# A change to a kernel

A Trainium2 kernel in Tile for eight cores. Each change is traced through the code before it is run; then its result is given, and at the end why.

## The inputs

From the reference program:

~~~python
D_MODEL = 1024
BATCH = 1
SEQ = 1024
DEPTH = 1
D_CONV_A = D_MODEL
D_CONV_B = D_MODEL
K_SHORT = 3
K_CONF = 31
D_IN = 3 * D_CONV_A + 2 * D_CONV_B + 2 * D_MODEL
N_GROUPS = 4
EXPERTS_PER_GROUP = 8
N_EXPERTS = N_GROUPS * EXPERTS_PER_GROUP
TOP_K = 2
D_EXPERT = D_MODEL // 2
BLOCK_ROWS = 128
RMS_EPS = 1e-6
LN_EPS = 1e-5
kernel_name = "hybrid_shortconv_conformer_hmoe_block"
_drawn_inputs = setup_float32
def setup_float32(seed: int = 0) -> dict:
    key = jax.random.key(0)
    ks = jax.random.split(key, 24)
    D, L = D_MODEL, DEPTH
    def nrm(k, shape, scale):
        return jax.random.normal(k, shape, jnp.float32) * scale
    return {
        "x": nrm(ks[0], (BATCH, SEQ, D), 1.0),
        "c": nrm(ks[1], (BATCH, D), 1.0),
        "w_ada": nrm(ks[2], (L, D, 6 * D), 0.5 * D ** -0.5),
        "b_ada": nrm(ks[3], (L, 6 * D), 0.02),
        "g_norm1": 1.0 + nrm(ks[4], (L, D), 0.05),
        "w_in": nrm(ks[5], (L, D, D_IN), D ** -0.5),
        "conv_a": nrm(ks[6], (L, K_SHORT, D_CONV_A), K_SHORT ** -0.5),
        "w_a_out": nrm(ks[7], (L, D_CONV_A, D), D_CONV_A ** -0.5),
        "conv_b": nrm(ks[8], (L, K_CONF, D_CONV_B), K_CONF ** -0.5),
        "b_conv_b": nrm(ks[9], (L, D_CONV_B), 0.02),
        "ln_conv_g": 1.0 + nrm(ks[10], (L, D_CONV_B), 0.05),
        "ln_conv_b": nrm(ks[11], (L, D_CONV_B), 0.02),
        "w_b_out": nrm(ks[12], (L, D_CONV_B, D), D_CONV_B ** -0.5),
        "w_o": nrm(ks[13], (L, D, D), D ** -0.5),
        "g_norm2": 1.0 + nrm(ks[14], (L, D), 0.05),
        "w_router_g": nrm(ks[15], (L, D, N_GROUPS), D ** -0.5),
        "b_router_g": nrm(ks[16], (L, N_GROUPS), 0.01),
        "w_router_e": nrm(ks[17], (L, D, N_EXPERTS), D ** -0.5),
        "b_router_e": nrm(ks[18], (L, N_EXPERTS), 0.01),
        "w_gate": nrm(ks[19], (L, N_EXPERTS, D, D_EXPERT), D ** -0.5),
        "w_up": nrm(ks[20], (L, N_EXPERTS, D, D_EXPERT), D ** -0.5),
        "w_down": nrm(ks[21], (L, N_EXPERTS, D_EXPERT, D), D_EXPERT ** -0.5),
        "g_final": 1.0 + nrm(ks[22], (D,), 0.05),
    }
def setup_float32(seed=0):
    import zlib
    import numpy as np
    out = dict(_drawn_inputs(seed))
    spreads = {}
    factors = {'b_conv_b': 8.0,
     'ln_conv_g': 6.513,
     'ln_conv_b': 8.0,
     'g_norm2': 3.245,
     'b_router_g': 8.0,
     'b_router_e': 6.962}
    for name, (base, spread) in spreads.items():
        noise = np.random.default_rng([zlib.crc32(name.encode()), seed]).standard_normal(out[name].shape)
        drawn = base * np.exp(spread * noise) if base else spread * noise
        out[name] = __import__('jax').numpy.asarray(drawn.astype(out[name].dtype))
    for name, factor in factors.items():
        out[name] = (out[name] * factor).astype(out[name].dtype)
    return out
def setup_inputs():
    return {k: jnp.asarray(v).astype(jnp.bfloat16) for k, v in setup_float32(0).items()}
~~~

## The kernel

This version passes the check below. Parts that the changes do not touch are left out, as marked.

~~~python
from concourse import mybir
import concourse.bass as bass
from concourse import masks
from concourse.replica_groups import get_cc_xor_peer_info
BF = mybir.dt.bfloat16
F32 = mybir.dt.float32
F16 = mybir.dt.float16
U32 = mybir.dt.uint32
I32 = mybir.dt.int32
ALU = mybir.AluOpType
ACTF = mybir.ActivationFunctionType
RG = [list(range(8))]
ALL = ("core_a", "core_b", "hbm")
class Pinned:
    def __init__(self, tc, engine):
        self.tc, self.engine = tc, engine
    def __getattr__(self, name):
        call = getattr(self.engine, name)
        def pinned(*a, **k):
            ins = call(*a, **k)
            return ins if ins is None else self.tc.keep_in_program_order(ins)
        return pinned
def input_shard_spec():
    return {
        "conv_a": (None, None, ALL),
        "conv_b": (None, None, ALL),
        "b_conv_b": (None, ALL),
        "w_gate": (None, ALL, None, None),
        "w_up": (None, ALL, None, None),
        "w_down": (None, ALL, None, None),
    }
def kernel(tc, ins, outs):
    nc = tc.nc
    with nc.allow_non_contiguous_dma(reason="small vectors"):
        _body(tc, nc, ins, outs)
def _body(tc, nc, ins, outs):
    from contextlib import ExitStack
    es = ExitStack()
    with es:
        cst = es.enter_context(tc.tile_pool(name="cst", bufs=1))
        wp = es.enter_context(tc.tile_pool(name="wp", bufs=1))
        wk = es.enter_context(tc.tile_pool(name="wk", bufs=1))
        ps = es.enter_context(tc.tile_pool(name="ps", bufs=1, space=bass.MemoryType.PSUM))
        dr = es.enter_context(tc.tile_pool(name="dr", bufs=1, space=bass.MemoryType.DRAM))
        arena = wp.tile([128, 6, 8192], BF, name="arena")
        def big(slot, dt=BF):
            a = arena[:, slot, :]
            return a if dt == BF else a.bitcast(dt)
        def t2(name, shape, dt):
            return wk.tile(shape, dt, name=name, tag="t2", bufs=9)
        def t4(name, shape, dt=F32):
            return wk.tile(shape, dt, name=name, tag="t4", bufs=4)
        def t8(name, shape, dt):
            return wk.tile(shape, dt, name=name, tag="t8", bufs=3)
        def bank(dtype=F32):
            n = 512 if dtype == F32 else 1024
            return ps.tile([128, n], dtype, name="bank", tag="bank", bufs=8)
        V, A, T, G, Q = (Pinned(tc, e) for e in (nc.vector, nc.scalar, nc.tensor, nc.gpsimd, nc.sync))
        queue = []
        def dep(a, b):
            tc.add_manual_dep(a.ins, b.ins.name, mybir.DependencyInfo(mybir.DependencyClass.Sync, mybir.DependencyReason.DATA),
                              reason="pace")
        def bulk(out, in_, window=4, after=None):
            d = Q.dma_start(out=out, in_=in_)
            if after is not None:
                dep(d, after)
            if len(queue) >= window:
                dep(d, queue[-window])
            queue.append(d)
            return d
        ug = wk.tile([128, 1056], F16, name="ug")
        nc.vector.memset(ug[:], 0.0)
        def warm(n):
            p = bank()
            for _ in range(n):
                T.matmul(p[:], idb[:], ug[:, 0:512], start=True, stop=True)
        pid = nc.sync.partition_id()
        vecA = cst.tile([16, 128], BF, name="vecA")
        nc.scalar.dma_start(out=vecA[0:8, :], in_=ins["c"].rearrange("o (k p) -> (o k) p", p=128))
        nc.scalar.dma_start(out=vecA[8:16, :], in_=ins["g_norm1"].rearrange("o (k p) -> (o k) p", p=128))
        cb = cst.tile([8, 512], BF, name="cb")
        nc.vector.memset(cb[:], 0.0)
        cva = cst.tile([28, 128], BF, name="cva")
        nc.scalar.dma_start(out=cb[0:7, :].rearrange("g (s c) -> g s c", s=4), in_=ins["conv_b"][0, 0:28, :].rearrange("(g s) c -> g s c", s=4))
        nc.scalar.dma_start(out=cb[7:8, 0:384].rearrange("g (s c) -> g s c", s=3), in_=ins["conv_b"][0, 28:31, :].rearrange("(g s) c -> g s c", s=3))
        nc.scalar.dma_start(out=cva[0:3, :], in_=ins["conv_a"][0])
        nc.scalar.dma_start(out=cva[3:4, :], in_=ins["b_conv_b"][:])
        nc.gpsimd.dma_start(out=cva[4:12, :], in_=ins["ln_conv_g"].rearrange("o (k p) -> (o k) p", p=128))
        nc.gpsimd.dma_start(out=cva[12:20, :], in_=ins["ln_conv_b"].rearrange("o (k p) -> (o k) p", p=128))
        nc.gpsimd.dma_start(out=cva[20:28, :], in_=ins["g_norm2"].rearrange("o (k p) -> (o k) p", p=128))
        wada1 = t4("wada1", [128, 8, 256], BF)
        w_ada = ins["w_ada"][0].rearrange("(k p) f -> p k f", p=128)
        for q in range(2):
            bulk(wada1[:, 4 * q:4 * q + 4, :], w_ada[:, 4 * q:4 * q + 4, bass.ds(pid * 256, 256)])
        bada1 = cst.tile([2, 256], BF, name="bada1")
        nc.vector.memset(bada1[:], 0.0)
        nc.sync.dma_start(out=bada1[0:1, :], in_=ins["b_ada"][:, bass.ds(pid * 256, 256)])
        xr_t = big(0)
        xr = xr_t.rearrange("p (n d) -> p n d", n=8)
# ... lines 100 to 102 left out
        B_, C_, X_, U_, V_, GA_, GB_ = range(7)
# ... lines 104 to 106 left out
        def load_win(s):
            bulk(win[:, s, :, :], w_in[:, s, :, bass.ds(pid * 128, 128)])
        load_win(V_)
        load_win(U_)
# ... lines 111 to 114 left out
        for q in range(4):
            bulk(wada2[:, 2 * q:2 * q + 2, :], w_ada[:, 2 * q:2 * q + 2, bass.ds(pid * 512 + 2048, 512)])
        bada2 = cst.tile([1, 512], BF, name="bada2")
        nc.sync.dma_start(out=bada2[:], in_=ins["b_ada"][:, bass.ds(pid * 512 + 2048, 512)])
        load_win(GA_)
        load_win(GB_)
        id32 = cst.tile([128, 128], F32, name="id32")
        idb = cst.tile([128, 128], BF, name="idb")
        with tc.high_priority():
            masks.make_identity(nc, id32[:])
            nc.vector.tensor_copy(idb[:], id32[:])
        idh = cst.tile([8, 8], F16, name="idh")
        nc.vector.tensor_copy(idh[:], id32[0:8, 0:8])
        onesb = cst.tile([128, 128], BF, name="onesb")
        nc.vector.memset(onesb[:], 1.0)
        mhalf = cst.tile([128, 8], F32, name="mhalf")
        nc.vector.memset(mhalf[:], -0.5)
        ones1 = cst.tile([1, 2], BF, name="ones1")
        nc.vector.memset(ones1[:], 0.0)
        nc.vector.memset(ones1[:, 0:1], 1.0)
        dum = cst.tile([128, 2], F32, name="dum")
# ... lines 136 to 138 left out
        vTa = cst.tile([128, 16], F32, name="vTa")
        V.tensor_copy(vTa[:], pv[:, 0:16])
        g1T = vTa[:, 8:16]
        scf = cst.tile([128, 8], F32, name="scf")
        A.activation(scf[:], vTa[:, 0:8], ACTF.Silu)
        scb = cst.tile([128, 8, 2], F16, name="scb")
# ... lines 145 to 151 left out
        ss = cst.tile([128, 8], F32, name="ss")
        rst = cst.tile([128, 8], F32, name="rst")
        dgx = wk.tile([128, 8, 128], F16, name="dgx", tag="dgx")
        hT_t = big(2, F16)
        hT = hT_t.rearrange("p (k t) -> p k t", k=8)
        def square(n, eng):
            junk = t2("junk", [128, 1024], BF)
            if eng is A:
                A.activation(junk[:], xr[:, n, :], ACTF.Square, accum_out=ss[:, n:n + 1])
            else:
                V.scalar_tensor_tensor(junk[:], xr[:, n, :], 1.0, xr[:, n, :], ALU.mult, ALU.mult, accum_out=ss[:, n:n + 1])
        def rst_of(a, b):
            V.tensor_scalar(rst[:, a:b], ss[:, a:b], 1.0 / 1024, 1e-6, ALU.mult, ALU.add)
            G.tensor_tensor(rst[:, a:b], rst[:, a:b], mhalf[:, a:b], ALU.pow)
        def dg_of(m, eng):
            if eng is A:
                A.activation(dgx[:, m, :], id32[:], ACTF.Copy, scale=rst[:, m:m + 1])
            else:
                V.tensor_scalar(dgx[:, m, :], id32[:], rst[:, m:m + 1], None, ALU.mult)
        square(0, A)
        mod1 = cst.tile([2, 256], F32, name="mod1")
        V.tensor_copy(mod1[:], pm[0:2, 0:256])
        modr = cst.tile([16, 256], F32, name="modr")
        with tc.collective(replica_groups=RG, shared_outs=[modr[:]], sems=1) as cc:
            inc = cc.remote_dma_broadcast_einops(modr[:], mod1[:], remote_sem=cc.sems[0], repeat="R p f -> S (R p) f")
            square(1, V)
# ... lines 178 to 188 left out
        def xhat(hf, ns, ks, banks):
            for n in ns:
                for k, p in zip(ks, banks):
                    T.matmul(p[:, n * 128:(n + 1) * 128], xr[:, 4 * hf + n, k * 128:(k + 1) * 128], dgx[:, 4 * hf + n, :], start=True, stop=True)
        def modulate(hf, ks, banks):
            for k, p in zip(ks, banks):
                o = hT[:, k, hf * 512:(hf + 1) * 512]
                if k % 2 == 0:
                    V.tensor_scalar(o, p[:], A1[:, k:k + 1], modT[:, k:k + 1], ALU.mult, ALU.add)
                else:
                    A.activation(o, p[:], ACTF.Identity, bias=modT[:, k:k + 1], scale=A1[:, k:k + 1])
        first = [bank() for _ in range(6)]
        xhat(0, range(4), range(6), first)
# ... lines 202 to 204 left out
        mrow = cst.tile([128, 2, 8, 2], F32, name="mrow")
        V.tensor_copy(mrow[:].rearrange("p j r h -> p (j r h)"), pmT[:, 0:32])
        modT_ = cst.tile([128, 8, 2], F32, name="modT")
        V.tensor_tensor(modT_[:].rearrange("p r j -> p j r"), mrow[:, :, :, 0], mrow[:, :, :, 1], ALU.add)
        modT = modT_[:].rearrange("p r j -> p (r j)")
        A1 = cst.tile([128, 8], F32, name="A1")
# ... lines 211 to 219 left out
        xo = cst.tile([128, 1024], BF, name="xo")
# ... lines 221 to 224 left out
        for t, nm in ((wa, "w_a_out"), (wb, "w_b_out"), (wo, "w_o")):
            v = ins[nm][0].rearrange("(k p) f -> p k f", p=128)
            for q in range(4):
                bulk(t[:, 2 * q:2 * q + 2, :], v[:, 2 * q:2 * q + 2, :])
        bulk(xo[:], ins["x"][0][bass.ds(pid * 128, 128), :])
        g2b = cst.tile([128, 1024], BF, name="g2b")
        bulk(g2b[:], ins["g_norm2"][:].to_broadcast([128, 1024]))
        wr = cst.tile([128, 8, 36], BF, name="wr")
        bulk(wr[:, :, 0:4], ins["w_router_g"][0].rearrange("(k p) f -> p k f", p=128))
        bulk(wr[:, :, 4:36], ins["w_router_e"][0].rearrange("(k p) f -> p k f", p=128))
        rb = cst.tile([128, 36], BF, name="rb")
        bulk(rb[:, 0:4], ins["b_router_g"][:].to_broadcast([128, 4]))
        bulk(rb[:, 4:36], ins["b_router_e"][:].to_broadcast([128, 32]))
        triu = cst.tile([128, 128], BF, name="triu")
        nc.gpsimd.affine_select(out=triu[:], in_=onesb[:], pattern=[[1, 128]], base=0, channel_multiplier=-1,
                                compare_op=ALU.is_gt, fill=0.0)
        iof = cst.tile([128, 128], F32, name="iof")
        nc.gpsimd.iota(iof[:], pattern=[[1, 128]], base=0, channel_multiplier=0, allow_small_or_imprecise_dtypes=True)
        thr = cst.tile([128, 8], F32, name="thr")
        nc.gpsimd.iota(thr[:], pattern=[[128, 8]], base=0, channel_multiplier=0, allow_small_or_imprecise_dtypes=True)
        iob = cst.tile([128, 128], BF, name="iob")
        nc.gpsimd.tensor_copy(iob[:], iof[:])
        tok = cst.tile([128, 8, 4], F32, name="tok")
        nc.gpsimd.iota(tok[:], pattern=[[128, 8], [0, 4]], base=0, channel_multiplier=1, allow_small_or_imprecise_dtypes=True)
        row_of = cst.tile([128, 8, 4], F32, name="row_of")
        for q in range(4):
            nc.gpsimd.iota(row_of[32 * q:32 * q + 32], pattern=[[32, 8], [0, 4]], base=256 * q, channel_multiplier=1,
                           allow_small_or_imprecise_dtypes=True)
        same4 = cst.tile([128, 128], F32, name="same4")
        nc.gpsimd.memset(same4[:], 1.0)
        for sign, base in ((1, 0), (-1, 3)):
            v4 = same4[:].rearrange("p (j c) -> p j c", c=4)
            nc.gpsimd.affine_select(out=v4, in_=v4, pattern=[[-4 * sign, 32], [0, 4]], base=base, channel_multiplier=sign,
                                    compare_op=ALU.is_ge, fill=0.0)
        epsc = cst.tile([128, 1], F32, name="epsc")
        nc.vector.memset(epsc[:], 1e-6)
        dump = cst.tile([128, 1], F32, name="dump")
        nc.gpsimd.iota(dump[:], pattern=[[1, 1]], base=1024, channel_multiplier=1, allow_small_or_imprecise_dtypes=True)
        wrf = cst.tile([128, 8, 36], F32, name="wrf")
        wrh = cst.tile([128, 2, 8, 36], BF, name="wrh")
        vals = cst.tile([128, 8, 4, 3], F16, name="vals")
        nc.gpsimd.tensor_copy(vals[:, :, :, 0], tok[:])
        pc = bank(BF)
        for s in range(4):
            for i in range(4):
                nc.tensor.transpose(pc[32 * s:32 * s + 32, 8 * i:8 * i + 8], cb[:, s * 128 + 32 * i:s * 128 + 32 * i + 32],
                                    idb[0:8, 0:8], tile_position=(0, 32 * s))
        nc.tensor.transpose(pc[:, 32:60], cva[:], idb[0:28, 0:28])
        cvT = cst.tile([128, 60], F32, name="cvT")
        nc.vector.tensor_copy(cvT[:], pc[:, 0:60])
        lng, lnb, g2T = cvT[:, 36:44], cvT[:, 44:52], cvT[:, 52:60]
        mask = cst.tile([128, 32], F32, name="mask")
        nc.gpsimd.tensor_tensor(mask[:], id32[:, 0:32], id32[:, 32:64], ALU.add)
        nc.gpsimd.tensor_tensor(mask[:], mask[:], id32[:, 64:96], ALU.add)
        nc.gpsimd.tensor_tensor(mask[:], mask[:], id32[:, 96:128], ALU.add)
        nc.gpsimd.tensor_scalar(mask[:], mask[:], 0.5, None, ALU.mult)
        Wd = cst.tile([128, 32, 32], BF, name="Wd")
        nc.vector.tensor_tensor(Wd[:], mask[:].unsqueeze(1).to_broadcast([128, 32, 32]),
                                cvT[:, 0:32].unsqueeze(2).to_broadcast([128, 32, 32]), ALU.mult)
        diag = cst.tile([128, 3, 128], BF, name="diag")
        for j in range(3):
            nc.vector.tensor_scalar(diag[:, j, :], idb[:], cvT[:, 32 + j:33 + j], None, ALU.mult)
        def zhalf(s, h, eng=nc.tensor):
            p = bank()
            for k in range(8):
                eng.matmul(p[:], win[:, s, k, :], hT[:, k, h * 512:(h + 1) * 512], start=(k == 0), stop=(k == 7))
            return p
        sv = t4("sv", [128, 1024])
        ca = t2("ca", [128, 1024], F16)
        ba = t2("ba", [128, 1024], F16)
        pa = wk.tile([128, 1026], F16, name="pa")
        nc.vector.memset(pa[:], 0.0)
        snd1 = t4("snd1", [128, 8, 2, 128], F16)
        rcv1 = cst.tile([128, 8, 2, 128], F16, name="rcv1")
        def second_half():
            for q in range(2):
                ks = range(4 * q, 4 * q + 4)
                banks = [bank() for _ in ks]
                xhat(1, range(4), ks, banks)
                modulate(1, ks, banks)
        u4 = t8("u4", [128, 4, 1052], F16)
        for h in range(2):
            c = slice(h * 512, (h + 1) * 512)
            z = zhalf(V_, h)
            nc.scalar.activation(sv[:, c], z[:], ACTF.Tanh, scale=0.5)
            z = zhalf(U_, h)
            nc.vector.scalar_tensor_tensor(ug[:, 15 + h * 512:15 + (h + 1) * 512], sv[:, c], 1.0, z[:], ALU.add, ALU.mult)
            if h == 0:
                second_half()
            lo, hi = ((0, 524), (524, 1052))[h]
            for i in range(4):
                for s in range(4):
                    eng = nc.scalar.copy if s == 3 else nc.vector.tensor_copy
                    eng(u4[32 * s:32 * s + 32, i, lo:hi], ug[32 * i:32 * i + 32, lo + s:hi + s])
            z = zhalf(C_, h)
            nc.scalar.copy(ca[:, c], z[:])
            z = zhalf(X_, h)
            nc.vector.tensor_tensor(pa[:, 1 + h * 512:1 + (h + 1) * 512], z[:], ca[:, c], ALU.mult)
            z = zhalf(B_, h)
            nc.scalar.copy(ba[:, c], z[:])
        pm2 = bank()
        for k in range(8):
            nc.tensor.matmul(pm2[0:1, :], scb[:, k, 0:1], wada2[:, k, :], start=(k == 0), stop=(k == 7))
        mod2 = cst.tile([1, 512], F16, name="mod2")
        nc.vector.tensor_tensor(mod2[:], pm2[0:1, :], bada2[:], ALU.add)
        modr2 = cst.tile([8, 512], F16, name="modr2")
        with tc.collective(replica_groups=RG, shared_outs=[modr2[:]], sems=1) as cc:
            inc = cc.remote_dma_broadcast_einops(modr2[:], mod2[:], remote_sem=cc.sems[0], repeat="R p f -> S (R p) f")
            cc.wait_inc(cc.sems[0], inc, acquire=[modr2[:]])
# ... lines 334 to 346 left out
        def a2a(dst, src):
            d = dst[:].rearrange("p r a t -> p r (a t)")
            s = src[:].rearrange("p r a t -> p r (a t)")
            with tc.collective(replica_groups=RG, shared_outs=[dst[:]], sems=1) as cc:
                inc = cc.remote_dma_broadcast_einops(d, s, remote_sem=cc.sems[0], rearrange="R p S f -> S p R f")
                cc.wait_inc(cc.sems[0], inc, acquire=[dst[:]])
# ... lines 353 to 355 left out
        def gate(i, h):
            z = zhalf((GA_, GB_)[i], h, T)
            A.activation(snd2[:, 4 * h:4 * h + 4, i, :], z[:].rearrange("p (s t) -> p s t", s=4), ACTF.Tanh, scale=0.5)
# ... lines 359 to 365 left out
        sh2T = cst.tile([128, 32], F16, name="sh2T")
# ... lines 367 to 372 left out
        cr = cst.tile([128, 36], F32, name="cr")
# ... lines 374 to 379 left out
        st = cst.tile([128, 4], F32, name="st")
# ... lines 381 to 385 left out
        ones32 = cst.tile([128, 128], F32, name="ones32")
# ... lines 387 to 391 left out
        part = dr.tile([1152, 1024], BF, name="part")
        zer = wk.tile([128, 1024], BF, name="zer", tag="dgx")
        nc.vector.memset(zer[:], 0.0)
        gu = [None] * 4
        dn = [None] * 4
        def load_gu(e, half, after=None):
            if half == 0:
                t = big(e)
                gu[e] = [t[:, 4096 * i:4096 * (i + 1)].rearrange("p (k f) -> p k f", k=8) for i in range(2)]
            v = ins[("w_gate", "w_up")[half]][0, e].rearrange("(k p) f -> p k f", p=128)
            for q in range(4):
                bulk(gu[e][half][:, 2 * q:2 * q + 2, :], v[:, 2 * q:2 * q + 2, :], after=after if q == 0 else None)
        def load_dn(e, after=None):
            if e % 2 == 0:
                t = big(4 + e // 2)
                dn[e:e + 2] = [t[:, 4096 * i:4096 * (i + 1)].rearrange("p (k f) -> p k f", k=4) for i in range(2)]
            v = ins["w_down"][0, e].rearrange("(k p) f -> p k f", p=128)
            for r in range(4):
                bulk(dn[e][:, r:r + 1, :], v[:, r:r + 1, :], after=after if r == 0 else None)
# ... lines 411 to 419 left out
        ohs = cst.tile([8, 8, 128], F16, name="ohs")
# ... lines 421 to 423 left out
        A2 = cst.tile([128, 1024], F32, name="A2")
        def row(j):
            p = bank()
            T.matmul(p[:], ohs[:, j, :], modr2[:], start=True, stop=True)
            return p
        def row_copy(dst, j, scale=1.0):
            for h in range(2):
                A.activation(dst[:, h * 512:(h + 1) * 512], row(j + h)[:], ACTF.Copy, scale=scale)
# ... lines 432 to 458 left out
        A2T = cst.tile([128, 8], F32, name="A2T")
# ... lines 460 to 473 left out
        x1 = cst.tile([128, 1024], F32, name="x1")
        ss2 = cst.tile([128, 8], F32, name="ss2")
        y2 = t4("y2", [128, 1024])
        xT = t4("xT", [128, 2, 8, 128], BF)
        pl = bank()
        cols = (slice(0, 512), slice(512, 768), slice(768, 1024))
# ... lines 480 to 484 left out
        def logits(c):
            for k in range(c.start // 128, c.stop // 128):
                for a, b in ((0, 0), (0, 1), (1, 0)):
                    T.matmul(pl[:, 0:36], xT[:, a, k, :], wrh[:, b, k, :], start=(k == 0 and a + b == 0), stop=(k == 7 and a == 1))
        turned = []
        def high(i):
            A.copy(xT[:, 0, turned[i][0], :], turned[i][1])
# ... lines 492 to 504 left out
        def low(i):
            ks, p = turned[i]
            V.tensor_tensor(xT[:, 1, ks, :], p, xT[:, 0, ks, :], ALU.subtract)
            logits(cols[i])
        high(1)
        high(2)
        low(0)
        V.tensor_reduce(ss2[:, 3:4], ss2[:, 0:3], mybir.AxisListType.X, ALU.add)
        V.tensor_scalar(ss2[:, 4:5], ss2[:, 3:4], 1.0 / 1024, 1e-6, ALU.mult, ALU.add)
        G.tensor_tensor(ss2[:, 5:6], ss2[:, 4:5], mhalf[:, 0:1], ALU.pow)
        low(1)
        low(2)
        rs2 = ss2[:, 5:6]
        h2b = t2("h2b", [128, 1024], BF)
        for h in range(2):
            c = slice(h * 512, (h + 1) * 512)
            V.scalar_tensor_tensor(h2b[:, c], y2[:, c], rs2, sh2[:, c], ALU.mult, ALU.add)
        h2all = dr.tile([1024, 1024], BF, name="h2all")
        lg = cst.tile([128, 40], F32, name="lg")
        V.memset(lg[:], -1e30)
        V.scalar_tensor_tensor(lg[:, 0:4], pl[:, 0:4], rs2, cr[:, 0:4], ALU.mult, ALU.add)
        le = cst.tile([128, 32], F32, name="le")
        V.scalar_tensor_tensor(le[:], pl[:, 4:36], rs2, cr[:, 4:36], ALU.mult, ALU.add)
        gm = cst.tile([128, 8], F32, name="gm")
        gi = cst.tile([128, 8], U32, name="gi")
        V.max_with_indices(gm[:], gi[:], lg[:, 0:8])
        r_ = cst.tile([128, 16], F32, name="r_")
        V.tensor_copy(r_[:, 0:1], gi[:, 0:1])
        V.tensor_scalar(r_[:, 1:2], gm[:, 0:1], -1.0, None, ALU.mult)
        ex = cst.tile([128, 4], F32, name="ex")
        A.activation(ex[:], lg[:, 0:4], ACTF.Exp, bias=r_[:, 1:2], accum_out=r_[:, 2:3])
        pen = cst.tile([128, 4], F32, name="pen")
        V.tensor_scalar(pen[:], iof[:, 0:4], r_[:, 0:1], -1e30, ALU.not_equal, ALU.mult)
        V.tensor_tensor(le[:].rearrange("p (g e) -> p g e", g=4), le[:].rearrange("p (g e) -> p g e", g=4),
                                pen[:].unsqueeze(2).to_broadcast([128, 4, 8]), ALU.add)
        em = cst.tile([128, 8], F32, name="em")
        ei = cst.tile([128, 8], U32, name="ei")
        V.max_with_indices(em[:], ei[:], le[:])
        V.tensor_copy(r_[:, 4:6], ei[:, 0:2])
        V.tensor_tensor(r_[:, 6:7], em[:, 1:2], em[:, 0:1], ALU.subtract)
        A.activation(r_[:, 7:8], r_[:, 6:7], ACTF.Exp)
        V.tensor_scalar(r_[:, 8:9], r_[:, 7:8], 1.0, r_[:, 2:3], ALU.add, ALU.mult)
        V.reciprocal(r_[:, 9:10], r_[:, 8:9])
        V.tensor_tensor(r_[:, 10:11], r_[:, 9:10], r_[:, 7:8], ALU.mult)
        A.activation(dum[:, 1:2], r_[:, 7:8], ACTF.Silu)
        w32 = cst.tile([128, 2, 32], F32, name="w32")
        V.tensor_scalar(w32[:, 0, :], iof[:, 0:32], r_[:, 4:5], r_[:, 9:10], ALU.is_equal, ALU.mult)
        V.tensor_scalar(w32[:, 1, :], iof[:, 0:32], r_[:, 5:6], r_[:, 10:11], ALU.is_equal, ALU.mult)
        ws = cst.tile([128, 8, 4], F32, name="ws")
        V.tensor_tensor(ws[:].rearrange("p s e -> p (s e)"), w32[:, 0, :], w32[:, 1, :], ALU.add)
        wl = cst.tile([128, 8, 4], F32, name="wl")
        halves = [h2all[:, 0:512], h2all[:, 512:1024]]
        with tc.collective(replica_groups=RG, shared_outs=[*halves, wl[:]], sems=3) as cc:
            for h in range(2):
                inc = cc.remote_dma_broadcast_einops(halves[h], h2b[:, h * 512:(h + 1) * 512], remote_sem=cc.sems[h], repeat="R p f -> S (R p) f")
# ... lines 560 to 564 left out
        sel = cst.tile([128, 8, 4], BF, name="sel")
        got_wl = nc.vector.tensor_scalar(sel[:], wl[:], 0.0, None, ALU.is_gt)
        load_dn(0, got_wl)
        nsel = cst.tile([128, 32], F32, name="nsel")
        nc.vector.tensor_scalar(nsel[:], wl[:].rearrange("p r e -> p (r e)"), 0.0, 4096.0, ALU.is_le, ALU.mult)
        def ranks(flags, n):
            p = bank()
            nc.tensor.matmul(p[:, 0:8 * n], triu[:], flags[:].rearrange("p r e -> p (r e)"), start=True, stop=False)
            for j in range(7):
                nc.tensor.matmul(p[:, n * (j + 1):8 * n], onesb[:], flags[:, j:j + 1, :].to_broadcast([128, 7 - j, n]), start=False, stop=(j == 6))
            return p
        prk = ranks(sel, 4)
        pcnt = bank()
        for R in range(8):
            nc.tensor.matmul(pcnt[:, 0:4], onesb[:], sel[:, R, :], start=(R == 0), stop=(R == 7))
        rk = cst.tile([128, 8, 4], F32, name="rk")
        nc.vector.tensor_tensor(rk[:].rearrange("p r e -> p (r e)"), prk[:, 0:32], nsel[:], ALU.add)
        rkb = cst.tile([128, 8, 4], BF, name="rkb")
        nc.vector.tensor_copy(rkb[:], rk[:])
        nc.vector.scalar_tensor_tensor(vals[:, :, :, 1], row_of[:], -1024.0, rk[:], ALU.add, ALU.subtract)
        nc.vector.tensor_copy(vals[:, :, :, 2], wl[:])
        over = cst.tile([128, 8], F32, name="over")
        nc.vector.memset(over[:], -1e9)
        V.tensor_scalar(over[:, 0:4], pcnt[:, 0:4], -128.0, None, ALU.add)
        ocnt = cst.tile([128, 34], F32, name="ocnt")
        overi = cst.tile([128, 3], I32, name="overi")
        gix = cst.tile([128, 4], U32, name="gix")
        six = cst.tile([128, 4], U32, name="six")
        wsl = cst.tile([128, 4], F32, name="wsl")
        xe_t = t8("xe", [128, 4, 1024], BF)
        xes = [xe_t[:, e, :] for e in range(4)]
        def slots(rank, val, ix, xe, between=lambda: None, n=128):
            S, pix = t2("S", [128, 8, 128], BF), bank()
            V.tensor_tensor(S[:, :, 0:n], iob[:, 0:n].unsqueeze(1).to_broadcast([128, 8, n]), rank.to_broadcast([128, 8, n]), ALU.is_equal)
            between()
            for R in range(8):
                T.matmul(pix[0:n, 0:3], S[:, R, 0:n], val(R), start=(R == 0), stop=(R == 7))
            gi_, si_, w_ = (t[0:n] for t in ix)
            A.copy(gi_, pix[0:n, 0:1])
            got = nc.gpsimd.indirect_dma_start(out=xe[0:n], out_offset=None, in_=h2all[:], in_offset=bass.IndirectOffsetOnAxis(ap=gi_, axis=0))
            A.activation(si_, pix[0:n, 1:2], ACTF.Identity, bias=dump[0:n, 0:1])
            A.copy(w_, pix[0:n, 2:3])
            return got
        engines = [mybir.EngineType.PE, mybir.EngineType.DVE, mybir.EngineType.Activation, mybir.EngineType.Pool, mybir.EngineType.SP]
        gots = []
        for e in range(4):
            gots.append(slots(rkb[:, :, e:e + 1], lambda R: vals[:, R, e, :], [t[:, e:e + 1] for t in (gix, six, wsl)], xes[e]))
            if e < 3:
                warm(2)
        load_gu(2, 1, gots[0])
        load_dn(1)
        for h in range(2):
            load_gu(3, h)
        load_dn(2)
        load_dn(3)
        gfq = cst.tile([128, 256], BF, name="gfq")
        bulk(gfq[:], ins["g_final"].rearrange("(c f) -> c f", c=4).unsqueeze(0).to_broadcast([32, 4, 256]))
        x1d = dr.tile([128, 1024], F32, name="x1d")
        x1q = t4("x1q", [128, 4, 256])
        bulk(x1d[:], x1[:])
        bulk(x1q[:], x1d[:].rearrange("(q p) (c f) -> (p c) q f", q=4, c=4))
        XT = [t2("xeT", [128, 8, 128], BF) for _ in range(2)]
        def front(xe, xeT, n=128):
            p = bank(BF)
            for k in range(8):
                T.transpose(p[:, k * n:(k + 1) * n], xe[0:n, k * 128:(k + 1) * 128], idb[0:n, 0:n])
            A.copy(xeT[:, :, 0:n], p[:, 0:8 * n].rearrange("p (k t) -> p k t", k=8))
        def mid(w, xeT, n=128):
            pg, pu = bank(), bank()
            sg = t2("sg", [128, 4, 128], F32)
            hh = t2("hh", [128, 4, 128], BF)
            gv, uv = (p[:, 0:4 * n].rearrange("p (j t) -> p j t", j=4) for p in (pg, pu))
            for js in ((0, 1), (2, 3)):
                for half, p in enumerate((gv, uv)):
                    for j in js:
                        for k in range(8):
                            T.matmul(p[:, j, :], w(half, k, j), xeT[:, k, 0:n], start=(k == 0), stop=(k == 7))
                r = slice(js[0], js[1] + 1)
                A.activation(sg[:, r, 0:n], gv[:, r, :], ACTF.Silu)
                V.tensor_tensor(hh[:, r, 0:n], uv[:, r, :], sg[:, r, 0:n], ALU.mult)
            return hh
        chunks = (slice(0, 512), slice(512, 768), slice(768, 1024))
        def back(w, hh, weight, ix, n=128):
            Y = t2("Y", [128, 1024], BF)
            py = [bank() for _ in chunks]
            for i, ks in ((0, (0, 1)), (1, (0, 1)), (0, (2, 3)), (1, (2, 3)), (2, range(4))):
                c = chunks[i]
                for k in ks:
                    T.matmul(py[i][0:n, 0:c.stop - c.start], hh[:, k, 0:n], w(k, c), start=(k == 0), stop=(k == 3))
            for p, c in zip(py, chunks):
                V.scalar_tensor_tensor(Y[0:n, c], p[0:n, 0:c.stop - c.start], weight[0:n], gt2[0:n, c], ALU.mult, ALU.mult)
            nc.gpsimd.indirect_dma_start(out=part[:], out_offset=bass.IndirectOffsetOnAxis(ap=ix[0:n], axis=0),
                                         in_=Y[0:n], in_offset=None, compute_op=ALU.add)
        rk2 = cst.tile([128, 8, 4], F32, name="rk2")
        om = cst.tile([128, 8], F32, name="om")
        oi = cst.tile([128, 8], U32, name="oi")
        oh = cst.tile([128, 5], F32, name="oh")
        orw = cst.tile([128, 2, 8, 4], F32, name="orw")
        ors = cst.tile([128, 2, 8, 1], F32, name="ors")
        orb = cst.tile([128, 8, 1], BF, name="orb")
        oval = cst.tile([128, 8, 3], F16, name="oval")
        oix = cst.tile([128, 1], U32, name="oix")
        osix = cst.tile([128, 2], U32, name="osix")
        ow = cst.tile([128, 2], F32, name="ow")
        oxe = [t2("oxe", [128, 1024], BF) for _ in range(2)]
        oxT = t2("oxT", [128, 8, 128], BF)
        def over_slots(b, between=lambda: None, n=128):
            V.max_with_indices(om[:], oi[:], over[:])
            V.tensor_copy(oh[:, 4:5], oi[:, 0:1])
            V.tensor_copy(overi[:, 1 + b:2 + b], oi[:, 0:1])
            V.tensor_scalar(oh[:, 0:4], iof[:, 0:4], oh[:, 4:5], None, ALU.is_equal)
            V.tensor_tensor(orw[:, 0], rk2[:], oh[:, 0:4].unsqueeze(1).to_broadcast([128, 8, 4]), ALU.mult)
            V.tensor_tensor(orw[:, 1], wl[:], oh[:, 0:4].unsqueeze(1).to_broadcast([128, 8, 4]), ALU.mult)
            V.tensor_reduce(ors[:], orw[:], mybir.AxisListType.X, ALU.add)
            V.tensor_copy(orb[:], ors[:, 0])
            V.scalar_tensor_tensor(oval[:, :, 1:2], row_of[:, :, 0:1], -1024.0, ors[:, 0], ALU.add, ALU.subtract)
            V.tensor_copy(oval[:, :, 2:3], ors[:, 1])
            slots(orb[:], lambda R: oval[:, R, :], [oix[:], osix[:, b:b + 1], ow[:, b:b + 1]], oxe[b][:], between, n)
            V.scalar_tensor_tensor(over[:, 0:4], oh[:, 0:4], -float(n), over[:, 0:4], ALU.mult, ALU.add)
            V.scalar_tensor_tensor(rk2[:], oh[:, 0:4].unsqueeze(1).to_broadcast([128, 8, 4]), -float(n), rk2[:], ALU.mult, ALU.add)
        def over_e(b):
            return nc.values_load(overi[0:1, 1 + b:2 + b], engines=engines[:1], min_val=0, max_val=3)
        def over_mid(b, n=128):
            e = over_e(b)
            return mid(lambda half, k, j: arena[:, bass.ds(e, 1), half * 4096 + k * 512 + j * 128:half * 4096 + k * 512 + j * 128 + 128].rearrange("p s f -> p (s f)"), oxT, n)
        dnv = arena[:, 4:6, :].rearrange("p s (h k f) -> p (s h) k f", h=2, k=4)
        def over_back(b, hh, n=128):
            e = over_e(b)
            back(lambda k, c: dnv[:, bass.ds(e, 1), k, c].rearrange("p s f -> p (s f)"), hh, ow[:, b:b + 1], osix[:, b:b + 1], n)
        def main(e):
            return mid(lambda half, k, j: gu[e][half][:, k, j * 128:(j + 1) * 128], XT[e % 2])
        def finish(e, hh):
            back(lambda k, c: dn[e][:, k, c], hh, wsl[:, e:e + 1], six[:, e:e + 1])
        V.tensor_scalar(rk2[:], rk[:], -128.0, None, ALU.add)
        V.tensor_copy(oval[:, :, 0:1], tok[:, :, 0:1])
        def fronts():
            front(xes[0], XT[0])
            front(xes[1], XT[1])
        over_slots(0, fronts, 64)
        V.tensor_scalar(ocnt[:, 0:1], om[:, 0:1], 0.0, None, ALU.is_gt)
        V.tensor_tensor(ocnt[:, 1:33].rearrange("p (e i) -> p e i", e=4), over[:, 0:4].unsqueeze(2).to_broadcast([128, 4, 8]),
                        thr[:].unsqueeze(1).to_broadcast([128, 4, 8]), ALU.is_gt)
        V.tensor_reduce(ocnt[:, 33:34], ocnt[:, 0:33], mybir.AxisListType.X, ALU.add)
        V.tensor_copy(overi[:, 0:1], ocnt[:, 33:34])
        more = nc.values_load(overi[0:1, 0:1], engines=engines, min_val=0, max_val=33)
        finish(0, main(0))
        front(xes[2], XT[0])
        finish(1, main(1))
        front(xes[3], XT[1])
        front(oxe[0], oxT, 64)
        finish(2, main(2))
        with tc.If(more > 0):
            over_back(0, over_mid(0, 64), 64)
            with tc.If(more > 1):
                over_slots(1)
        finish(3, main(3))
        with tc.If(more > 1):
            front(oxe[1], oxT)
            over_slots(0)
            over_back(1, over_mid(1))
            with tc.If(more > 2):
                front(oxe[0], oxT)
                over_slots(1)
                over_back(0, over_mid(0))
                with tc.If(more > 3):
                    with tc.For_i(3, more, 1):
                        front(oxe[1], oxT)
                        over_back(1, over_mid(1))
                        over_slots(1)
        A.activation(dum[:, 0:1], epsc[:], ACTF.Sqrt)
        warm(12)
        mrc_t, oall_t = big(0), big(1)
        mrc = mrc_t.rearrange("p (q r f) -> p q r f", q=4, r=8)
        oall = oall_t.rearrange("p (q r f) -> p q r f", q=4, r=8)
        o_v = outs[0][0].rearrange("(r q p) (c f) -> (p c) q r f", r=8, q=4, c=4)
        parts = [mrc[:, q] for q in range(4)]
        mine = [oall[:, q, 0, :] for q in range(4)]
        pieces = [oall[:, q, 1:8, :] for q in range(4)]
        x2 = t4("x2", [128, 4, 256])
        ss3 = cst.tile([128, 12], F32, name="ss3")
        def norm_a(q):
            V.tensor_tensor(x2[:, q, :], psums[q][:, 0:256], x1q[:, q, :], ALU.add)
            junk = t2("junk3", [128, 512], F32)
            V.scalar_tensor_tensor(junk[:, 0:256], x2[:, q, :], 1.0, x2[:, q, :], ALU.mult, ALU.mult, accum_out=ss3[:, q:q + 1])
        def norm_b(q):
            T.matmul(psums[q][:, 256:257], same4[:], ss3[:, q:q + 1], start=True, stop=True)
            A.activation(ss3[:, 4 + q:5 + q], psums[q][:, 256:257], ACTF.Sqrt, scale=1.0 / 1024, bias=epsc[:])
        def norm_c(q):
            V.reciprocal(ss3[:, 8 + q:9 + q], ss3[:, 4 + q:5 + q])
            V.scalar_tensor_tensor(mine[q], x2[:, q, :], ss3[:, 8 + q:9 + q], gfq[:], ALU.mult, ALU.mult)
        psums = []
        def add_up(q, rs):
            for R in rs:
                T.matmul(psums[q][:, 0:256], idb[:], mrc[:, q, R, :], start=(R == 0), stop=(R == 7))
        def send(cc, qs):
            for arm in tc.SwitchCoreId([mybir.EngineType.Pool, mybir.EngineType.SP], n=128):
                rank = arm.logical % 8
                if rank == 0:
                    inc = sum(bin(get_cc_xor_peer_info(arm.logical + q, q).peer_dma_mask).count("1") for q in range(1, 8))
                    for q in qs:
                        cc.wait_inc(cc.sems[4 + q], inc, acquire=[pieces[q]])
                        nc.sync.dma_start(out=o_v[:, q], in_=oall[:, q])
                else:
                    to = get_cc_xor_peer_info(arm.logical, rank)
                    for q in qs:
                        cc.remote_dma(oall[:, q, rank, :], mine[q], remote_sem=cc.sems[4 + q], pid=to.peer_pid,
                                      routing_id=to.peer_routing_id, dma_engine_mask=to.peer_dma_mask)
        with tc.collective(replica_groups=RG, shared_outs=parts + pieces, sems=8) as cc:
            for q in range(4):
                inc = cc.remote_dma_broadcast_einops(parts[q], part[256 * q:256 * q + 256, :].rearrange("t (c f) -> (t c) f", c=4),
                                                     remote_sem=cc.sems[q], rearrange="R (S p) f -> S p R f")
            for q in range(4):
                cc.wait_inc(cc.sems[q], inc, acquire=[parts[q]])
                psums.append(bank())
                add_up(q, range(8))
                if q:
# ... lines 781 to 790 left out
~~~

## The check

Each version is built for the chip and then run in the instruction-level simulator with its race detector on. The run must end, and the outputs must be finite and agree with the reference within bounds. A version can fail by a data race, a semaphore race, a deadlock, NaN or inf, wrong values, a read of memory that it has not written, or a refusal by the build. The simulator fills memory that was never written with NaN and refuses most reads of bytes that still belong to an earlier tile. Tile gives a tile its slot at its first write; tiles of one tag take their slots in the order in which the code first writes them, while other ready work may be reordered; a deadlock over slots is found when the kernel is built.

## Change 1, to the kernel above

~~~diff
--- before.py
+++ after.py
@@ -47,7 +47,7 @@
             a = arena[:, slot, :]
             return a if dt == BF else a.bitcast(dt)
         def t2(name, shape, dt):
-            return wk.tile(shape, dt, name=name, tag="t2", bufs=9)
+            return wk.tile(shape, dt, name=name, tag="t2", bufs=11)
         def t4(name, shape, dt=F32):
             return wk.tile(shape, dt, name=name, tag="t4", bufs=4)
         def t8(name, shape, dt):
@@ -244,6 +244,8 @@
         nc.gpsimd.iota(thr[:], pattern=[[128, 8]], base=0, channel_multiplier=0, allow_small_or_imprecise_dtypes=True)
         iob = cst.tile([128, 128], BF, name="iob")
         nc.gpsimd.tensor_copy(iob[:], iof[:])
+        iob2 = cst.tile([128, 64], BF, name="iob2")
+        nc.gpsimd.tensor_scalar(iob2[:], iof[:, 0:64], 128.0, None, ALU.add)
         tok = cst.tile([128, 8, 4], F32, name="tok")
         nc.gpsimd.iota(tok[:], pattern=[[128, 8], [0, 4]], base=0, channel_multiplier=1, allow_small_or_imprecise_dtypes=True)
         row_of = cst.tile([128, 8, 4], F32, name="row_of")
@@ -262,8 +264,8 @@
         nc.gpsimd.iota(dump[:], pattern=[[1, 1]], base=1024, channel_multiplier=1, allow_small_or_imprecise_dtypes=True)
         wrf = cst.tile([128, 8, 36], F32, name="wrf")
         wrh = cst.tile([128, 2, 8, 36], BF, name="wrh")
-        vals = cst.tile([128, 8, 4, 3], F16, name="vals")
-        nc.gpsimd.tensor_copy(vals[:, :, :, 0], tok[:])
+        vals = cst.tile([128, 8, 4, 4], F16, name="vals")
+        nc.gpsimd.tensor_copy(vals[:, :, :, 1], tok[:])
         pc = bank(BF)
         for s in range(4):
             for i in range(4):
@@ -581,34 +583,41 @@
         nc.vector.tensor_tensor(rk[:].rearrange("p r e -> p (r e)"), prk[:, 0:32], nsel[:], ALU.add)
         rkb = cst.tile([128, 8, 4], BF, name="rkb")
         nc.vector.tensor_copy(rkb[:], rk[:])
-        nc.vector.scalar_tensor_tensor(vals[:, :, :, 1], row_of[:], -1024.0, rk[:], ALU.add, ALU.subtract)
+        nc.vector.scalar_tensor_tensor(vals[:, :, :, 0], row_of[:], -1024.0, rk[:], ALU.add, ALU.subtract)
         nc.vector.tensor_copy(vals[:, :, :, 2], wl[:])
         over = cst.tile([128, 8], F32, name="over")
         nc.vector.memset(over[:], -1e9)
-        V.tensor_scalar(over[:, 0:4], pcnt[:, 0:4], -128.0, None, ALU.add)
-        ocnt = cst.tile([128, 34], F32, name="ocnt")
+        V.tensor_scalar(over[:, 0:4], pcnt[:, 0:4], -192.0, None, ALU.add)
+        ocnt = cst.tile([128, 37], F32, name="ocnt")
+        V.tensor_scalar(ocnt[:, 33:37], pcnt[:, 0:4], 128.0, None, ALU.is_gt)
+        V.tensor_tensor(ocnt[:, 0:32].rearrange("p (e i) -> p e i", e=4), over[:, 0:4].unsqueeze(2).to_broadcast([128, 4, 8]),
+                        thr[:].unsqueeze(1).to_broadcast([128, 4, 8]), ALU.is_gt)
+        V.tensor_reduce(ocnt[:, 32:33], ocnt[:, 0:32], mybir.AxisListType.X, ALU.add)
+        flag = cst.tile([128, 5], I32, name="flag")
+        V.tensor_copy(flag[:], ocnt[:, 32:37])
         overi = cst.tile([128, 3], I32, name="overi")
         gix = cst.tile([128, 4], U32, name="gix")
         six = cst.tile([128, 4], U32, name="six")
         wsl = cst.tile([128, 4], F32, name="wsl")
         xe_t = t8("xe", [128, 4, 1024], BF)
         xes = [xe_t[:, e, :] for e in range(4)]
-        def slots(rank, val, ix, xe, between=lambda: None, n=128):
+        def slots(rank, val, ix, xe, between=lambda: None, n=128, iota=iob, cols=(0, 1, 2)):
             S, pix = t2("S", [128, 8, 128], BF), bank()
-            V.tensor_tensor(S[:, :, 0:n], iob[:, 0:n].unsqueeze(1).to_broadcast([128, 8, n]), rank.to_broadcast([128, 8, n]), ALU.is_equal)
+            V.tensor_tensor(S[:, :, 0:n], iota[:, 0:n].unsqueeze(1).to_broadcast([128, 8, n]), rank.to_broadcast([128, 8, n]), ALU.is_equal)
             between()
             for R in range(8):
                 T.matmul(pix[0:n, 0:3], S[:, R, 0:n], val(R), start=(R == 0), stop=(R == 7))
             gi_, si_, w_ = (t[0:n] for t in ix)
-            A.copy(gi_, pix[0:n, 0:1])
+            gc, sc, wc = (pix[0:n, i:i + 1] for i in cols)
+            A.copy(gi_, gc)
             got = nc.gpsimd.indirect_dma_start(out=xe[0:n], out_offset=None, in_=h2all[:], in_offset=bass.IndirectOffsetOnAxis(ap=gi_, axis=0))
-            A.activation(si_, pix[0:n, 1:2], ACTF.Identity, bias=dump[0:n, 0:1])
-            A.copy(w_, pix[0:n, 2:3])
+            A.activation(si_, sc, ACTF.Identity, bias=dump[0:n, 0:1])
+            A.copy(w_, wc)
             return got
         engines = [mybir.EngineType.PE, mybir.EngineType.DVE, mybir.EngineType.Activation, mybir.EngineType.Pool, mybir.EngineType.SP]
         gots = []
         for e in range(4):
-            gots.append(slots(rkb[:, :, e:e + 1], lambda R: vals[:, R, e, :], [t[:, e:e + 1] for t in (gix, six, wsl)], xes[e]))
+            gots.append(slots(rkb[:, :, e:e + 1], lambda R: vals[:, R, e, 0:3], [t[:, e:e + 1] for t in (gix, six, wsl)], xes[e], cols=(1, 0, 2)))
             if e < 3:
                 warm(2)
         load_gu(2, 1, gots[0])
@@ -666,9 +675,12 @@
         oix = cst.tile([128, 1], U32, name="oix")
         osix = cst.tile([128, 2], U32, name="osix")
         ow = cst.tile([128, 2], F32, name="ow")
-        oxe = [t2("oxe", [128, 1024], BF) for _ in range(2)]
+        oxe = [t2("oxe", [128, 1024], BF) for _ in range(4)]
+        oix4 = cst.tile([128, 4], U32, name="oix4")
+        osix4 = cst.tile([128, 4], U32, name="osix4")
+        ow4 = cst.tile([128, 4], F32, name="ow4")
         oxT = t2("oxT", [128, 8, 128], BF)
-        def over_slots(b, between=lambda: None, n=128):
+        def over_slots(b):
             V.max_with_indices(om[:], oi[:], over[:])
             V.tensor_copy(oh[:, 4:5], oi[:, 0:1])
             V.tensor_copy(overi[:, 1 + b:2 + b], oi[:, 0:1])
@@ -679,58 +691,61 @@
             V.tensor_copy(orb[:], ors[:, 0])
             V.scalar_tensor_tensor(oval[:, :, 1:2], row_of[:, :, 0:1], -1024.0, ors[:, 0], ALU.add, ALU.subtract)
             V.tensor_copy(oval[:, :, 2:3], ors[:, 1])
-            slots(orb[:], lambda R: oval[:, R, :], [oix[:], osix[:, b:b + 1], ow[:, b:b + 1]], oxe[b][:], between, n)
-            V.scalar_tensor_tensor(over[:, 0:4], oh[:, 0:4], -float(n), over[:, 0:4], ALU.mult, ALU.add)
-            V.scalar_tensor_tensor(rk2[:], oh[:, 0:4].unsqueeze(1).to_broadcast([128, 8, 4]), -float(n), rk2[:], ALU.mult, ALU.add)
+            slots(orb[:], lambda R: oval[:, R, :], [oix[:], osix[:, b:b + 1], ow[:, b:b + 1]], oxe[b][:])
+            V.scalar_tensor_tensor(over[:, 0:4], oh[:, 0:4], -128.0, over[:, 0:4], ALU.mult, ALU.add)
+            V.scalar_tensor_tensor(rk2[:], oh[:, 0:4].unsqueeze(1).to_broadcast([128, 8, 4]), -128.0, rk2[:], ALU.mult, ALU.add)
         def over_e(b):
             return nc.values_load(overi[0:1, 1 + b:2 + b], engines=engines[:1], min_val=0, max_val=3)
-        def over_mid(b, n=128):
+        def over_mid(b):
             e = over_e(b)
-            return mid(lambda half, k, j: arena[:, bass.ds(e, 1), half * 4096 + k * 512 + j * 128:half * 4096 + k * 512 + j * 128 + 128].rearrange("p s f -> p (s f)"), oxT, n)
+            return mid(lambda half, k, j: arena[:, bass.ds(e, 1), half * 4096 + k * 512 + j * 128:half * 4096 + k * 512 + j * 128 + 128].rearrange("p s f -> p (s f)"), oxT)
         dnv = arena[:, 4:6, :].rearrange("p s (h k f) -> p (s h) k f", h=2, k=4)
-        def over_back(b, hh, n=128):
+        def over_back(b, hh):
             e = over_e(b)
-            back(lambda k, c: dnv[:, bass.ds(e, 1), k, c].rearrange("p s f -> p (s f)"), hh, ow[:, b:b + 1], osix[:, b:b + 1], n)
-        def main(e):
-            return mid(lambda half, k, j: gu[e][half][:, k, j * 128:(j + 1) * 128], XT[e % 2])
+            back(lambda k, c: dnv[:, bass.ds(e, 1), k, c].rearrange("p s f -> p (s f)"), hh, ow[:, b:b + 1], osix[:, b:b + 1])
+        def main(e, xT=None, n=128):
+            return mid(lambda half, k, j: gu[e][half][:, k, j * 128:(j + 1) * 128], XT[e % 2] if xT is None else xT, n)
         def finish(e, hh):
             back(lambda k, c: dn[e][:, k, c], hh, wsl[:, e:e + 1], six[:, e:e + 1])
-        V.tensor_scalar(rk2[:], rk[:], -128.0, None, ALU.add)
+        def more_slots(e):
+            slots(rkb[:, :, e:e + 1], lambda R: vals[:, R, e, 1:4], [t[:, e:e + 1] for t in (oix4, osix4, ow4)], oxe[e][:], n=64, iota=iob2, cols=(0, 2, 1))
+        def more_of(e):
+            with tc.If(has_more[e] > 0):
+                front(oxe[e], oxT, 64)
+                back(lambda k, c: dn[e][:, k, c], main(e, oxT, 64), ow4[:, e:e + 1], osix4[:, e:e + 1], 64)
+        V.tensor_scalar(vals[:, :, :, 3], vals[:, :, :, 0], 128.0, None, ALU.add)
+        V.tensor_scalar(rk2[:], rk[:], -192.0, None, ALU.add)
         V.tensor_copy(oval[:, :, 0:1], tok[:, :, 0:1])
-        def fronts():
-            front(xes[0], XT[0])
-            front(xes[1], XT[1])
-        over_slots(0, fronts, 64)
-        V.tensor_scalar(ocnt[:, 0:1], om[:, 0:1], 0.0, None, ALU.is_gt)
-        V.tensor_tensor(ocnt[:, 1:33].rearrange("p (e i) -> p e i", e=4), over[:, 0:4].unsqueeze(2).to_broadcast([128, 4, 8]),
-                        thr[:].unsqueeze(1).to_broadcast([128, 4, 8]), ALU.is_gt)
-        V.tensor_reduce(ocnt[:, 33:34], ocnt[:, 0:33], mybir.AxisListType.X, ALU.add)
-        V.tensor_copy(overi[:, 0:1], ocnt[:, 33:34])
-        more = nc.values_load(overi[0:1, 0:1], engines=engines, min_val=0, max_val=33)
+        _, (blocks, *has_more) = nc.values_load_multi_w_load_instructions(flag[0:1, 0:5], engines=engines, min_val=0, max_val=32)
+        front(xes[0], XT[0])
+        front(xes[1], XT[1])
+        more_slots(0)
         finish(0, main(0))
         front(xes[2], XT[0])
+        more_slots(1)
+        more_of(0)
         finish(1, main(1))
         front(xes[3], XT[1])
-        front(oxe[0], oxT, 64)
+        more_slots(2)
+        more_of(1)
         finish(2, main(2))
-        with tc.If(more > 0):
-            over_back(0, over_mid(0, 64), 64)
-            with tc.If(more > 1):
+        more_slots(3)
+        more_of(2)
+        more_of(3)
+        finish(3, main(3))
+        with tc.If(blocks > 0):
+            over_slots(0)
+            with tc.If(blocks > 1):
                 over_slots(1)
-        finish(3, main(3))
-        with tc.If(more > 1):
-            front(oxe[1], oxT)
-            over_slots(0)
-            over_back(1, over_mid(1))
-            with tc.If(more > 2):
-                front(oxe[0], oxT)
-                over_slots(1)
-                over_back(0, over_mid(0))
-                with tc.If(more > 3):
-                    with tc.For_i(3, more, 1):
-                        front(oxe[1], oxT)
-                        over_back(1, over_mid(1))
-                        over_slots(1)
+            front(oxe[0], oxT)
+            over_back(0, over_mid(0))
+            with tc.If(blocks > 1):
+                front(oxe[1], oxT)
+                over_back(1, over_mid(1))
+                with tc.For_i(2, blocks, 1):
+                    over_slots(0)
+                    front(oxe[0], oxT)
+                    over_back(0, over_mid(0))
         A.activation(dum[:, 0:1], epsc[:], ACTF.Sqrt)
         warm(12)
         mrc_t, oall_t = big(0), big(1)
~~~

### Trace

1. Hunks in order.
   - Tag t2 goes from 9 to 11 buffers.
   - `iob2` is added (BF16, 64 columns).
   - `vals` grows to four columns; tok moves to column 1 and the row term to column 0.
   - `over` subtracts 192. `ocnt` is relaid as 0:32, 32 and 33:37, and `flag` [128,5] is new.
   - `slots` gains `iota` and `cols`.
   - `oxe` becomes four tiles, with new `oix4`, `osix4`, `ow4`.
   - `over_slots`, `over_mid` and `over_back` become fixed at 128 rows.
   - `more_slots`, `more_of` and `vals[...,3]` are new.
   - Five loaded values replace `more`, and the tail of conditionals is rewritten.

2. SBUF space. A t2 buffer is 2048 bytes, so t2 grows by 4096 to 22528.
   - Pools wp and wk: arena 98304, t2 22528, t4 4 × 4096 = 16384, t8 3 × 8416 = 25248, `ug` 2112, `dgx` 2048, `pa` about 2080. Sum 168704.
   - Printed cst tiles of 512 bytes and up, with the other medium ones down to 72 bytes: about 35500.
   - Remaining printed cst tiles, padded to 32 bytes, new ones included: about 4130.
   - Total about 208340. The Trainium skill's page on SBUF gives about 208 KiB usable, 212992 bytes.
   - About 4650 bytes remain. `gt2`, `sh2` and the receive tile behind `snd2` have left-out declarations; if they use t4 or t8 they add nothing. The printed sum fits; the residue is a risk that cannot be closed here.

3. Column order. Does each reader take the right column?
   - Main call: `vals[:, R, e, 0:3]` is (row, tok, wl), and `cols=(1, 0, 2)` gives gather = tok, scatter = row, weight = wl.
   - `more_slots`: `vals[:, R, e, 1:4]` is (tok, wl, row+128), and `cols=(0, 2, 1)` gives tok, row+128, wl.
   - `over_slots` keeps `oval` as (tok, row, weight) with the default (0, 1, 2).
   All three agree.

4. Row arithmetic. Column 0 is row_of − 1024 − rk, and `dump` is 1024 + p.
   - First block, rk = p: the result is row_of.
   - Second block, rk = 128 + p: column 3 adds 128, and the result is row_of again.
   - For selected rows column 0 lies in [−2047, −1], exact in F16. Unselected entries are near −5000 to −6100, finite, and meet a zero in S.
   - An empty slot has tok 0, weight 0 and scatter row 1024 + p, inside the 1152 rows of `part`.
   The reindexing is right.

5. Ranks in BF16. `iob2` holds 128..191, all exact. `rkb` is exact to 256, and larger ranks round to 256 or more, so none falls into 128..191. Unselected ranks carry 4096. `rk2 = rk - 192` is then matched against 0..127; ranks 192..319 map there exactly, and larger ones round to at least 128. Main, extra and overflow blocks cover 0..127, 128..191 and 192 upward with no overlap.

6. Counts. `over[e] > thr[i]` with thr = 0, 128, ..., 896 counts ceil((cnt − 192)/128) when positive; the greatest over is 832, giving 7, within eight columns. The sum over four experts is at most 28, under `max_val=32`. Columns 0:32, 32 and 33:37 are all written before `V.tensor_copy(flag[:], ocnt[:, 32:37])`, so flag[0] is `blocks` and flag[1:5] is `has_more`. With cnt = 150, has_more is 1 and blocks adds 0; with cnt = 200, has_more is 1 and blocks adds 1.

7. New operands. `iob2` is a GpSimd operation from SBUF to SBUF, so PSUM is not touched. `V.tensor_scalar(ocnt[:, 33:37], pcnt[:, 0:4], ...)` has one PSUM input and an SBUF output, which the Trainium skill's page on PSUM allows for VectorE. Two-input VectorE lines start every operand at partition 0, so no quadrant differs. `vals[..., 3]` is written after the main slots and before the first `more_slots`. `overi[:, 0:1]` is no longer written, and no line reads it now.

8. Slots of t2. Can first writes outrun eleven slots? The long-lived tiles are two `XT`, four `oxe` and `oxT`: seven. S, `sg`, `hh` and `Y` take the other four, as many rotating slots as before (2 + 2 + 1 of 9).
   - Start: XT0, XT1, S, oxe0, then `sg`, `hh`, `Y` of `main(0)`: seven.
   - Middle, after `more_of(0)`: oxe1 and oxT are added; S has ended once its matmuls are done.
   - Last, `more_slots(3)`: XT0, XT1, oxe0..3, oxT and S make at most eight, plus a late `Y`. XT0 and oxe2 then fall free.
   Each release hangs on an earlier matmul or scatter, and none on a later write. No cycle is found.

9. `oxT` and the conditionals. `oxT` is first written inside `tc.If(has_more[0] > 0)`. Is it read when an arm is not taken? Every reader follows its own `front` in the same arm: 64 columns written and 64 read in `more_of`, 128 and 128 in the tail. `oxe[e]` is gathered outside the arm for 64 rows, and `front(oxe[e], oxT, 64)` reads 64. In the tail `over_slots(0)` rewrites all 128 rows of oxe[0] before `front(oxe[0], oxT)`. The bytes are written on every path.

10. Tail by hand.
    - blocks = 0: nothing runs.
    - blocks = 1: pick into buffer 0 and process it.
    - blocks = 2: picks 0 and 1 before the first processing; each has its own column in `overi`, `osix`, `ow` and its own `oxe`.
    - blocks = 4: the loop runs i = 2, 3, each trip picking into buffer 0 after the previous use.
    Each pick lowers `over` and `rk2` by 128, so the next maximum is right.

11. PSUM banks. `more_of` takes one bank for `front`, two for `mid`, three for `back`; `more_slots` takes one. Eight exist and use is in pinned order. Matmul groups within one `mid` bank run one after another, so a later start flag clears no open sum.

12. Scatter. Several accumulating DMAs write `part`; the Trainium skill's DMA page warns that overlapping accumulates lose writes. All go through `indirect_dma_start(out=part[:], ...)` on one tracked tile, so each waits for the earlier one, and indices are unique within one DMA (selected rows, or 1024 + p).

13. `values_load_multi_w_load_instructions` unpacks to a pair whose second part holds five values, matching `flag[0:1, 0:5]`. The Trainium skill does not say how many registers a sequencer may hold; five long-lived values against one before is modest.

14. Weighing. No printed line shows a race, an unwritten read or a wrong index. The leading doubt is SBUF space through left-out declarations, next register use. The riskiest new access is `oxT` first written in a conditional, closed by `front(oxe[e], oxT, 64)` standing in the same arm as its reader. The forecast is a pass.

Verdict before the run: it passes the check (chance of passing: 77 in 100).

### Result

The version passed the check.

## Why change 1 passed

A near version read memory that it had not written, or went out of bounds:

~~~text
concourse.bass_interp.WorkerFailure: Worker process crashed during simulation: 1 (exit code 1), 2 (exit code 1), 3 (exit code 1), 4 (exit code 1), 5 (exit code 1), 6 (exit code 1), 7 (exit code 1), 8 (exit code 1)
Worker 1 raised RuntimeError: Attempt to read data for sbuf tensor vals_344 (id: 57) accessed memory that's partially uninitialized
(The other workers' errors are in this exception's `raised`, and on stderr.)
~~~

From that version to this one (the hunks that bear on the fault; one other is left out):

~~~diff
--- before.py
+++ after.py
@@ -266,5 +266,5 @@
         wrh = cst.tile([128, 2, 8, 36], BF, name="wrh")
         vals = cst.tile([128, 8, 4, 4], F16, name="vals")
-        nc.gpsimd.tensor_copy(vals[:, :, :, 0], tok[:])
+        nc.gpsimd.tensor_copy(vals[:, :, :, 1], tok[:])
         pc = bank(BF)
         for s in range(4):
@@ -584,5 +584,5 @@
         rkb = cst.tile([128, 8, 4], BF, name="rkb")
         nc.vector.tensor_copy(rkb[:], rk[:])
-        nc.vector.scalar_tensor_tensor(vals[:, :, :, 1], row_of[:], -1024.0, rk[:], ALU.add, ALU.subtract)
+        nc.vector.scalar_tensor_tensor(vals[:, :, :, 0], row_of[:], -1024.0, rk[:], ALU.add, ALU.subtract)
         nc.vector.tensor_copy(vals[:, :, :, 2], wl[:])
         over = cst.tile([128, 8], F32, name="over")
@@ -602,20 +602,21 @@
         xe_t = t8("xe", [128, 4, 1024], BF)
         xes = [xe_t[:, e, :] for e in range(4)]
-        def slots(rank, val, ix, xe, between=lambda: None, n=128, iota=iob, col=1):
+        def slots(rank, val, ix, xe, between=lambda: None, n=128, iota=iob, cols=(0, 1, 2)):
             S, pix = t2("S", [128, 8, 128], BF), bank()
             V.tensor_tensor(S[:, :, 0:n], iota[:, 0:n].unsqueeze(1).to_broadcast([128, 8, n]), rank.to_broadcast([128, 8, n]), ALU.is_equal)
             between()
             for R in range(8):
-                T.matmul(pix[0:n, 0:4], S[:, R, 0:n], val(R), start=(R == 0), stop=(R == 7))
+                T.matmul(pix[0:n, 0:3], S[:, R, 0:n], val(R), start=(R == 0), stop=(R == 7))
             gi_, si_, w_ = (t[0:n] for t in ix)
-            A.copy(gi_, pix[0:n, 0:1])
+            gc, sc, wc = (pix[0:n, i:i + 1] for i in cols)
+            A.copy(gi_, gc)
             got = nc.gpsimd.indirect_dma_start(out=xe[0:n], out_offset=None, in_=h2all[:], in_offset=bass.IndirectOffsetOnAxis(ap=gi_, axis=0))
-            A.activation(si_, pix[0:n, col:col + 1], ACTF.Identity, bias=dump[0:n, 0:1])
-            A.copy(w_, pix[0:n, 2:3])
+            A.activation(si_, sc, ACTF.Identity, bias=dump[0:n, 0:1])
+            A.copy(w_, wc)
             return got
         engines = [mybir.EngineType.PE, mybir.EngineType.DVE, mybir.EngineType.Activation, mybir.EngineType.Pool, mybir.EngineType.SP]
         gots = []
         for e in range(4):
-            gots.append(slots(rkb[:, :, e:e + 1], lambda R: vals[:, R, e, :], [t[:, e:e + 1] for t in (gix, six, wsl)], xes[e]))
+            gots.append(slots(rkb[:, :, e:e + 1], lambda R: vals[:, R, e, 0:3], [t[:, e:e + 1] for t in (gix, six, wsl)], xes[e], cols=(1, 0, 2)))
             if e < 3:
                 warm(2)
@@ -709,10 +709,10 @@
             back(lambda k, c: dn[e][:, k, c], hh, wsl[:, e:e + 1], six[:, e:e + 1])
         def more_slots(e):
-            slots(rkb[:, :, e:e + 1], lambda R: vals[:, R, e, :], [t[:, e:e + 1] for t in (oix4, osix4, ow4)], oxe[e][:], n=64, iota=iob2, col=3)
+            slots(rkb[:, :, e:e + 1], lambda R: vals[:, R, e, 1:4], [t[:, e:e + 1] for t in (oix4, osix4, ow4)], oxe[e][:], n=64, iota=iob2, cols=(0, 2, 1))
         def more_of(e):
             with tc.If(has_more[e] > 0):
                 front(oxe[e], oxT, 64)
                 back(lambda k, c: dn[e][:, k, c], main(e, oxT, 64), ow4[:, e:e + 1], osix4[:, e:e + 1], 64)
-        V.tensor_scalar(vals[:, :, :, 3], vals[:, :, :, 1], 128.0, None, ALU.add)
+        V.tensor_scalar(vals[:, :, :, 3], vals[:, :, :, 0], 128.0, None, ALU.add)
         V.tensor_scalar(rk2[:], rk[:], -192.0, None, ALU.add)
         V.tensor_copy(oval[:, :, 0:1], tok[:, :, 0:1])
~~~

The easiest place to break is column 3 of `vals`. It is first written by `V.tensor_scalar(vals[:, :, :, 3], vals[:, :, :, 0], 128.0, None, ALU.add)`, which stands after the four main `slots` calls.

Those calls pass `vals[:, R, e, 0:3]`, and the matmul fills `pix[0:n, 0:3]`. They therefore touch only columns written earlier: 0 from `row_of` and `rk`, 1 from `tok`, 2 from `wl`. The first `more_slots` follows the write of column 3 and reads `1:4`. The reordering to (row, tok, wl, row+128) makes both triples contiguous, and `cols=(1, 0, 2)` and `cols=(0, 2, 1)` pick the right columns back out.

The near version passed `vals[:, R, e, :]` to the main calls and multiplied into `pix[0:n, 0:4]`, with column 3 still written later. Its message says that `vals_344` was read while "partially uninitialized". It names no instruction; the reader is likely the first main `slots` matmul, since columns 0 to 2 were already written there.

The deciding rule comes from the check and the message: a matmul's read of SBUF bytes not yet written is refused, even if the product's column goes unused.

On a chip. No chip run of this version is shown, and a pass in the simulator leaves that open.

The trace in hindsight. The forecast was right. Step 7 decided it ("written after the main slots and before the first `more_slots`"), with step 3's slices.

Step 2: "about 35500" and "about 4130" are wrong. Printed cst tiles of 72 bytes and up give about 37890 padded, the rest about 1760; the sum, about 39650, stays near the trace's 39630.

Step 4: "near −5000 to −6100" is wrong. Before rounding to F16, unselected entries lie between −5792 and −4097.

Step 8: "Each release hangs on an earlier matmul or scatter" is wrong. `sg` is last read by `V.tensor_tensor(hh...)`, still an earlier instruction.

The pass settles SBUF space, slots and the load of five values for the build. Step 2 rested partly on left-out declarations, and step 13 guessed at registers.

To carry over. When a tile gains a column that is filled later than the others, check that every earlier matmul's operand slice excludes it, and that reordered columns are mapped back for each caller.
